# A change to a kernel

A Trainium2 kernel in raw Bass. Each change is traced through the code before it is run; then its result is given, and at the end why.

## The inputs

From the reference program:

~~~python
D_MODEL = 1024
BATCH = 1
SEQ = 256
DEPTH = 2
DEC_BATCH = 8
DEC_SEQ = 1
PAST_LEN = 1024
PAGE_SIZE = 128
PLE_DIM = 256
SSD_EXPAND = 2
SSD_D_INNER = SSD_EXPAND * D_MODEL
SSD_HEADDIM = 64
SSD_HEADS = SSD_D_INNER // SSD_HEADDIM
SSD_GROUPS = 4
SSD_HPG = SSD_HEADS // SSD_GROUPS
SSD_STATE = 128
SSD_CONV = 4
SSD_CHUNK = 128
SSD_CONV_DIM = SSD_D_INNER + 2 * SSD_GROUPS * SSD_STATE
SSD_IN_DIM = SSD_D_INNER + SSD_CONV_DIM + SSD_HEADS
NSA_HEADS = 16
NSA_KV_HEADS = 4
NSA_REP = NSA_HEADS // NSA_KV_HEADS
NSA_HEAD_DIM = D_MODEL // NSA_HEADS
NSA_BLOCK = 64
NSA_TOP_BLOCKS = 16
NSA_WINDOW = 512
NSA_QBLK = 16
NSA_KV_SLOTS = 4
NSA_IN_DIM = NSA_HEADS * NSA_HEAD_DIM + 6 * NSA_KV_HEADS * NSA_HEAD_DIM + 3 * NSA_HEADS
N_EXPERTS = 16
N_EXPERT_GROUPS = 4
EXPERTS_PER_GROUP = N_EXPERTS // N_EXPERT_GROUPS
MOE_TOP_K = 2
D_FF_EXPERT = 512
N_SSD_LAYERS = (DEPTH + 1) // 2
N_NSA_LAYERS = DEPTH // 2
DEEPNORM_ALPHA = (2.0 * DEPTH) ** 0.25
LN_EPS = 1e-5
~~~

The reference program's inputs, by name, type and shape:

~~~text
x_prompt: float32 [1, 256, 1024]
x_sample: float32 [8, 1, 1024]
state_ssm: float32 [1, 8, 32, 64, 128]
state_conv: float32 [1, 8, 3, 3072]
cache_kv: float32 [1, 80, 128, 4, 4, 64]
cache_win: float32 [1, 8, 512, 2, 4, 64]
page_table: int32 [8, 8]
p_prompt: float32 [2, 1, 256, 256]
p_sample: float32 [2, 8, 1, 256]
ssd_w_in: float32 [1, 1024, 5152]
ssd_conv_w: float32 [1, 4, 3072]
ssd_conv_b: float32 [1, 3072]
ssd_dt_bias: float32 [1, 32]
ssd_a_log: float32 [1, 32]
ssd_d: float32 [1, 32]
ssd_norm_g: float32 [1, 2048]
ssd_w_out: float32 [1, 2048, 1024]
nsa_w_in: float32 [1, 1024, 2608]
nsa_pos_w: float32 [1, 2, 64, 4]
nsa_w_out: float32 [1, 1024, 1024]
ln1_g: float32 [2, 1024]
ln1_b: float32 [2, 1024]
ln2_g: float32 [2, 1024]
ln2_b: float32 [2, 1024]
router_w: float32 [1024, 16]
router_bias: float32 [16]
moe_w_gate: float32 [2, 16, 1024, 512]
moe_w_up: float32 [2, 16, 1024, 512]
moe_w_down: float32 [2, 16, 512, 1024]
ple_proj: float32 [2, 256, 1024]
ple_gate: float32 [2, 1024, 1024]
~~~

## The kernel

This version passes the check below. Parts that the changes do not touch are left out, as marked.

~~~python
from contextlib import ExitStack
import numpy as np
import concourse.bass as bass
from concourse import mybir
F32 = mybir.dt.float32
I32 = mybir.dt.int32
ALU = mybir.AluOpType
ACT = mybir.ActivationFunctionType
AX = mybir.AxisListType
P = 128
D = 1024
KD = D // P
SEQ = 256
DB = 8
T = SEQ + DB
# ... lines 16 to 19 left out
JC = CD // P
# ... lines 21 to 25 left out
NE, FF, EG = 16, 512, 4
# ... lines 27 to 37 left out
def trunk(nc, I, O):
    root = ExitStack()
    with root:
        def sem(name):
            return root.enter_context(nc.semaphore(name))
        def keep(name, shape, dt=F32):
            return root.enter_context(nc.sbuf_tensor(name, shape, dt))
# ... lines 45 to 76 left out
        def load_unit(sp, L, n, dst, part=slice(0, CH)):
# ... lines 78 to 104 left out
        router_sems = [sem("r_" + n) for n in ("log", "sig", "turn", "gate", "rank", "slots", "xtr", "xtok", "idx", "tok", "rows", "got", "over", "evac", "row0", "row1")]
        moe_sems = [sem("m_" + n) for n in ("gather", "packed", "gate_half", "gate_up", "silu", "hid", "turned", "ht", "down", "ys", "scatter", "acc")]
# ... lines 107 to 112 left out
        with ExitStack() as ssd:
            def sb(name, shape, dt=F32):
                return ssd.enter_context(nc.sbuf_tensor(name, shape, dt))
# ... lines 116 to 161 left out
            pt = [ssd.enter_context(nc.psum_tensor(f"ss{i}", [P, 512], F32)) for i in range(8)]
# ... lines 163 to 169 left out
            o_done, o_taken, d0, t0 = proj_done, proj_taken, JC + 1, 2 * JC + 1
# ... lines 171 to 193 left out
            with nc.Block() as block:
                @block.sync
                def _(sp):
# ... lines 197 to 231 left out
                    for c in range(3, 9):
# ... lines 233 to 237 left out
                        elif c == 4:
# ... lines 239 to 334 left out
                def _(act):
# ... lines 336 to 339 left out
                    def take_z(j):
                        act.wait_ge(z_done, j + 1)
                        A(zs[:, j, :], z_bank[:, 0:T], ACT.Copy).then_inc(z_taken, 1)
                    def scale_state(t):
                        b, g = t // 4, t % 4
                        act.wait_ge(dec_read, 4 * (t + 1))
                        for j in range(4 * g, 4 * g + 4):
                            last = A(std[b % 4][:, j, :], std[b % 4][:, j, :], ACT.Copy, scale=ex[:, j, DB + b:DB + b + 1])
# ... lines 348 to 368 left out
                    for m in range(1, NT):
# ... lines 370 to 373 left out
                        A(raw[:, m % 2, 3:SEQ + 3], pt[m % 4][:, 0:SEQ], ACT.Copy).then_inc(tile_taken, 1)
                        A(taps[:, j, 3, :], pt[m % 4][:, SEQ:T], ACT.Copy).then_inc(tile_taken, 1)
# ... lines 376 to 422 left out
                    for g in range(NG):
                        act.wait_ge(st_done, g + 1)
                        A(stp[:, 4 * g:4 * g + 4, :], st_bank[g][:].rearrange("p (j n) -> p j n", j=4), ACT.Copy).then_inc(st_taken, 1)
# ... lines 426 to 430 left out
                def _(pe):
# ... lines 432 to 479 left out
                    def turn(n):
                        bk = tr_bank[n % 3]
                        if n == 0:
                            pe.wait_ge(ex_ready, 1)
                        if n >= 3:
                            pe.wait_ge(tr_taken, 1 + n - 2)
                        pe.wait_ge(silu_done, 8 if n < 4 else 8 + 4 * ((n - 4) // 2 + 1))
                        for a in range(4):
                            if n < 2:
                                last = tr(bk[0:DB, a * P:(a + 1) * P], cv[:, JX + NG * n + a, SEQ:T], ident[:])
                            elif n < 4:
                                last = tr(bk[:, a * P:(a + 1) * P], cv[:, JX + a, (n - 2) * P:(n - 1) * P], ident[:])
                            else:
                                last = tr(bk[:, a * P:(a + 1) * P], cv[:, 4 * ((n - 4) // 2) + a, (n % 2) * P:(n % 2 + 1) * P], ident[:])
                        last.then_inc(tr_done, 1)
# ... lines 495 to 540 left out
                    def out_part(m, g):
# ... lines 542 to 550 left out
                        elif m == KD - 1:
# ... lines 552 to 561 left out
                    for m in range(1, NT):
# ... lines 563 to 565 left out
                        elif m == 7:
                            cumulate()
                        elif m == 10:
                            expand()
                        elif m == 12:
                            turn(0)
                            turn(1)
                        elif m == 13:
# ... lines 574 to 576 left out
                        elif m == 14:
                            turn(2)
                            turn(3)
                        elif m in (16, 20, 24):
                            n = 4 + 2 * ((m - 16) // 4)
                            turn(n)
                            turn(n + 1)
# ... lines 584 to 587 left out
                    turn(10)
                    turn(11)
# ... lines 590 to 618 left out
                def _(dve):
# ... lines 620 to 635 left out
                    def take_turn(n):
# ... lines 637 to 640 left out
                        elif n < 4:
# ... lines 642 to 686 left out
                    for m in range(1, NT):
# ... lines 688 to 693 left out
                        elif m == 8:
# ... lines 695 to 699 left out
                        elif m == 11:
# ... lines 701 to 704 left out
                        elif m == 12:
# ... lines 706 to 708 left out
                        elif m == 13:
                            take_turn(0)
                            take_turn(1)
                        elif m == 14:
                            dve.wait_ge(bc_pe, 2)
                            V.tensor_copy(bcdot[:], aux[:, 0:NG * DB].rearrange("p (g b) -> p g b", g=NG)).then_inc(bc_pe, 1)
                        elif m == 15:
                            take_turn(2)
                            take_turn(3)
                        elif m in (17, 21):
# ... lines 719 to 773 left out
                    for m in range(KD):
                        dve.wait_ge(o_done, d0 + m + 1)
# ... lines 776 to 835 left out
        def tail(L, out=None):
            ld_p, e_done, e_sig, e_out, e_proj, e_pre, e_evac = ple_sems
            r_log, r_sig, r_turn, r_gate, r_rank, r_slots, r_xtr, r_xtok, r_idx, r_tok, r_rows, r_got, r_over, r_evac, r_row0, r_row1 = router_sems
            gathered, packed, gu_half, gu_done, silu_ok, hid_ok, turned, ht_ok, down_done, ys_ok, sc_done, acc_ok = moe_sems
            tile3 = [(0, P), (P, P), (SEQ, DB)]
            NF, NP2 = FF // P, NE // 2
            n1, n2, n8 = NP2 * L, 2 * NP2 * L, 8 * NP2 * L
            with ExitStack() as st:
                def sb(name, shape, dt=F32):
                    return st.enter_context(nc.sbuf_tensor(f"{name}{L}", shape, dt))
                ple = sb("ple_projected", [P, KD, T])
                acc = sb("acc", [P, KD, T])
                sgt = mixed[:, 0:NP2 * T].rearrange("p (i t) -> p i t", i=NP2)
                hid = mixed[:, NP2 * T:NP2 * T + FF]
                ht = mixed[:, NP2 * T + FF:NP2 * T + 2 * FF].rearrange("p (f c) -> p f c", f=NF)
# ... lines 851 to 853 left out
                ys = sb("y_slots", [P, D])
# ... lines 855 to 857 left out
                    sb("sel", [P, 3, NE]), sb("cmp", [P, 3, EG, EG, EG]), sb("eq", [P, 3, EG, EG, EG]),
                    sb("rank", [P, 3, NE]), sb("insel", [P, 3, NE]), sb("gs", [P, 3, EG]), sb("best", [P, 3, EG]))
                score, wsum, slot, gover, cmax = sb("score", [P, 3, NE]), sb("wsum", [P, 3]), sb("slot", [P, 3, NE]), sb("gover", [P, 3, NE]), sb("cmax", [1, 1])
                route = sb("token_and_gates", [P, 3, 1 + NE])
                sel1 = sb("slot_onehot", [P, 3, NE * CAP])
                idxf, idxi, gcol = sb("slot_token", [P, NP2]), sb("slot_token_int", [P, NP2], I32), sb("slot_gate", [P, NP2])
                scT = sg[0:NE, 0:T]
                xtok = [xrow[:, 0, :], xrow[:, 1, :], ys[:]]
                over = xrow[:].rearrange("p a b -> p (a b)")
                osg, ohu, gox = over[:, 0:T], over[:, T:2 * T], over[0:NE, 2 * T:3 * T]
                ohid = over[:, 3 * T:(3 + NF) * T].rearrange("p (f t) -> p f t", f=NF)
                rs, sgm = sgt[:, 0:2, :], sgt[:, 2:4, :]
                gb = [st.enter_context(nc.psum_tensor(f"mg{L}{n}", [P, 512], F32)) for n in range(2)]
                hb = [st.enter_context(nc.psum_tensor(f"mh{L}{n}", [P, 512], F32)) for n in range(2)]
                ob = [st.enter_context(nc.psum_tensor(f"mo{L}{n}", [P, 512], F32)) for n in range(4)]
                scaled = sel1[:].rearrange("p q s -> p (q s)")[:, 0:(KD + 1) * (T + 2)].rearrange("p (k t) -> p k t", k=KD + 1)
                log_ev = sg[0:NE, 0:T + 1]
                gate_ev = xg[:].rearrange("p k c -> p (k c)")[:, 0:2 * (T + 2)].rearrange("p (a t) -> p a t", a=2)
                gate_bank = [ob[2], ob[3], ob[0], gb[0], ob[1], gb[1]]
                s_mean, s_cent, s_sq, s_var, s_sqrt, s_rs, s_gc, s_out = ln_sems
                ln_a = Norm(L, 0, xT, acc, rs, gb[0], gb[1], scaled)
                ln_b = Norm(L, 1, acc, xT, rs, hb[0], hb[1], scaled)
# ... lines 880 to 886 stand in the diff
                def overflow(eng, body, first=None, last=None):
                    n = eng.value_load(most[0:1, 0:1], min_val=0, max_val=T)
                    with eng.If(n > CAP):
                        if first is not None:
                            first()
                        with eng.Fori(0, NE) as e:
                            body(e)
                        if last is not None:
                            last()
                with nc.Block() as block:
                    @block.sync
                    def _(sp):
                        load_unit(sp, L, 3 * L, unit(3 * L))
                        sp.wait_ge(gu_half, L + 1)
                        for n in (8, 9):
                            load_unit(sp, L, n, unit(n), slice(0, CH // 2))
                        sp.wait_ge(gu_done, n2 + 1)
                        for n in (8, 9):
                            load_unit(sp, L, n, unit(n), slice(CH // 2, CH))
                        for n in range(10, 6 * NP2 + 2):
                            i, r = (n - 8) // 6, (n - 8) % 6
# ... lines 908 to 914 stand in the diff
                        if L == 1:
                            sp.dma_start(O["win_old"], I["cache_win"][:, 1:, :]).then_inc(win_out, 16)
                        def over_load(e):
                            sp.wait_ge(o_dve, NDV * e + 1)
                            for w, name in enumerate(("moe_w_gate", "moe_w_up", "moe_w_down")):
                                src = I[name][bass.ds(NE * L + e, 1)].rearrange("a p n -> (a p) n")
# ... lines 921 to 927 stand in the diff
                            sp.wait_ge(sc_done, n8 + 8 * NP2)
                            for c in range(2):
                                load_chunk(sp, c, I["nsa_w_in"][c])
                            sp.wait_ge(e_done, 4)
                            load_cmp(sp, 1, page)
                        if out is not None:
                            for m in range(0, KD, 2):
                                sp.wait_ge(e_out, KD * L + m + 2)
                                store(sp, out[:, m:m + 2, :], xT[:, m:m + 2, :])
                    @block.tensor
                    def _(pe):
                        tr, mm = nc.tensor.transpose, nc.tensor.matmul
                        def project(m):
                            if m == 0:
                                pe.wait_ge(ld_p, 32 * L + 32)
                            if m >= 4:
                                pe.wait_ge(e_pre, KD * L + m - 1)
                            for k in range(2):
                                last = mm(p_bank[m][:, 0:T], wple[:, k, m * P:(m + 1) * P], pT[:, k, :], start=k == 0, stop=k == 1)
                            last.then_inc(e_proj, 1)
                        ln_a.pe(pe, between=lambda: project(0))
                        for k in range(KD):
                            ln_a.scaled_ready(pe, k)
                            last = mm(hb[0][0:NE, 0:T + 1], rw[:, k, :], scaled[:, k, 0:T + 1], start=k == 0, stop=k == KD - 1)
                        last.then_inc(r_log, 1)
                        def turn_x(c):
# ... lines 954 to 956 left out
                            elif c >= 2:
# ... lines 958 to 964 left out
                        for q, (t0, n) in enumerate(tile3):
                            last = tr(hb[1][0:n, q * NE:(q + 1) * NE], scT[:, t0:t0 + n], ident[0:NE, 0:NE])
# ... lines 967 to 976 left out
                        for q, (t0, n) in enumerate(tile3):
                            for p in range(q):
                                mm(hb[0][0:n, q * NE:(q + 1) * NE], ones[:, 0:n], insel[:, p, :], start=p == 0, stop=False)
                            mm(hb[0][0:n, q * NE:(q + 1) * NE], tri[0:n, 0:n], insel[0:n, q, :], start=q == 0, stop=True)
                        for q, (t0, n) in enumerate(tile3):
                            last = mm(hb[0][:, 3 * NE:4 * NE], ones[0:n, :], insel[0:n, q, :], start=q == 0, stop=q == 2)
                        last.then_inc(r_rank, 1)
                        def slot_token(i, q, bank, at):
                            n = tile3[q][1]
                            return mm(bank[:, at:at + 1 + NE], sel1[0:n, q, i * P:(i + 1) * P], route[0:n, q, :], start=q == 0, stop=q == 2)
                        project(5)
                        project(6)
                        project(7)
                        pe.wait_ge(r_slots, 6 * L + 2)
                        pe.wait_ge(r_xtok, 6 * L + 6)
                        for a in range(2):
                            for k in range(4):
                                d = 4 * a + k
                                for q, (t0, n) in enumerate(tile3):
                                    last = mm(gb[a][:, k * P:(k + 1) * P], xtok[q][0:n, d * P:(d + 1) * P], sel1[0:n, q, 0:P], start=q == 0, stop=q == 2)
                            last.then_inc(gathered, 1)
                        pe.wait_ge(r_gate, 2 * L + 2)
                        pe.wait_ge(r_slots, 6 * L + 4)
                        for i in range(2):
                            for q in range(3):
                                last = slot_token(i, q, ob[0], i * (1 + NE))
                        last.then_inc(r_idx, 1)
                        def gates_over():
                            pe.wait_ge(e_pre, KD * (L + 1))
                            pe.wait_ge(r_over, 2 * L + 1)
                            for q, (t0, n) in enumerate(tile3):
                                last = tr(ob[2][0:NE, t0:t0 + n], gover[0:n, q, :], ident[0:n, 0:n])
                            last.then_inc(r_got, 1)
# ... lines 1010 to 1017 stand in the diff
                        def landed(n):
                            pe.wait_ge(ld_u[n % 8], unit_value(L, n))
                        def gate(i):
                            if i == 0:
# ... lines 1022 to 1027 stand in the diff
                                if k % 4 == 0:
                                    pe.wait_ge(packed, n2 + 2 * i + k // 4 + 1)
                                for s in range(2):
                                    last = mm(hb[0][s * CAP:(s + 1) * CAP, :], xg[:, k, s * CAP:(s + 1) * CAP],
                                              unit(6 * i + s)[:, k * FF:(k + 1) * FF], start=k == 0, stop=k == KD - 1)
                                if i == 0 and k == 3:
# ... lines 1034 to 1039 stand in the diff
                                if i < NP2 - 2 and k == KD - 2:
# ... lines 1041 to 1047 stand in the diff
                                              unit(6 * i + 2 + s)[:, k * FF:(k + 1) * FF], start=k == 0, stop=k == KD - 1)
# ... lines 1049 to 1056 stand in the diff
                        def down(i):
                            pe.wait_ge(ht_ok, n1 + i + 1)
                            if i >= 1:
                                pe.wait_ge(ys_ok, n2 + 2 * i)
# ... lines 1061 to 1092 stand in the diff
                            mm(gb[0][:, 0:T], ones[0:NE, :], gox, start=True, stop=True).then_inc(o_pe, 1)
                            pe.wait_ge(o_ld, 48 * e + 48)
                            for f in range(NF):
                                if f >= 1:
                                    pe.wait_ge(o_dve, NDV * e + 2 + 2 * f)
                                for w in range(2):
                                    wt = ring[:, 1, w * CH:(w + 1) * CH].rearrange("p (k n) -> p k n", k=KD)
                                    for k in range(KD):
                                        last = mm(hb[w][:, 0:T], wt[:, k, f * P:(f + 1) * P], xT[:, k, :], start=k == 0, stop=k == KD - 1)
                                last.then_inc(o_pe, 1)
                            wt = ring[:, 1, 2 * CH:3 * CH].rearrange("p (k n) -> p k n", k=NF)
                            for d in range(KD):
                                pe.wait_ge(o_dve, NDV * e + 2 + 2 * NF + d)
                                for k in range(NF):
                                    last = mm(ob[0][:, 0:T], wt[:, k, d * P:(d + 1) * P], ohid[:, k, :], start=k == 0, stop=k == NF - 1)
# ... lines 1108 to 1113 stand in the diff
                            if m % 4 == 0:
                                landed(n)
                            if m >= 6:
                                pe.wait_ge(e_evac, KD * L + m - 5)
                            wc = unit(n).rearrange("p (k n) -> p k n", k=KD)
                            for k in range(KD):
                                if m == 0:
                                    ln_b.scaled_ready(pe, k)
                                last = mm(gate_bank[m % 6][:, 0:T + 2], wc[:, k, (m % 4) * P:(m % 4 + 1) * P], scaled[:, k, :], start=k == 0, stop=k == KD - 1)
                            last.then_inc(e_done, 1)
                            if m == 0:
                                pe.wait_ge(ln_total, L + 1)
                                mm(hb[0][:, 0:T], ones[:], rs[:, 0, :], start=True, stop=True).then_inc(s_mean, 1)
                            if m == 2:
                                pe.wait_ge(ln_squares, L + 1)
                                mm(hb[1][:, 0:T], ones[:], rs[:, 1, :], start=True, stop=True).then_inc(s_var, 1)
                    @block.scalar
                    def _(act):
                        A_ = nc.scalar.activation
                        def take_projected(m):
                            act.wait_ge(e_proj, KD * L + m + 1)
                            A_(ple[:, m, :], p_bank[m][:, 0:T], ACT.Copy).then_inc(e_pre, 1)
                        def score_sigmoid():
                            act.wait_ge(r_evac, L + 1)
                            A_(scT, log_ev[:, 0:T], ACT.Sigmoid, bias=log_ev[:, T:T + 1]).then_inc(r_sig, 1)
                        ln_a.act(act, sg[0:1, FF - 1:FF], lambda: take_projected(0), score_sigmoid)
                        for m in range(1, 4):
                            take_projected(m)
                        for c in range(6):
                            t0, n = tile3[c // 2]
                            act.wait_ge(r_xtr, 6 * L + c + 1)
                            A_(xtok[c // 2][0:n, (c % 2) * 512:(c % 2 + 1) * 512], xtr_bank[c][0:n, :], ACT.Copy).then_inc(r_xtok, 1)
                            if c % 2 == 1:
                                act.wait_ge(r_xtok, 6 * L + c + 1)
                                act.dma_start(x_rows[L][t0:t0 + n, :], xtok[c // 2][0:n, :]).then_inc(r_rows, 16)
                        for m in range(4, KD):
                            take_projected(m)
                        def pack(i):
                            for a in range(2):
                                act.wait_ge(gathered, n2 + 2 * i + a + 1)
# ... lines 1154 to 1159 stand in the diff
                            if i >= 1:
                                act.wait_ge(hid_ok, n1 + i)
                            A_(sg[:], hb[0][:], ACT.Silu).then_inc(silu_ok, 1)
                            if i == 0:
                                act.wait_ge(r_got, L + 1)
# ... lines 1165 to 1186 stand in the diff
                        for k in range(KD):
                            act.wait_ge(s_cent, KD * ln_b.use + k + 1)
                            A_(xT[:, k, :], acc[:, k, :], ACT.Square).then_inc(s_sq, 1)
                        act.wait_ge(s_var, ln_b.use + 1)
                        A_(rs[:, 1, :], hb[1][:, 0:T], ACT.Sqrt, scale=1.0 / D, bias=epst[:, 0:1]).then_inc(s_sqrt, 1)
                        A_(sg[0:1, FF - 1:FF], epst[0:1, 0:1], ACT.Sigmoid)
                        for m in range(KD):
                            act.wait_ge(e_evac, KD * L + m + 1)
                            if m >= 2:
                                act.wait_ge(e_out, KD * L + m - 1)
                            A_(sgm[:, m % 2, :], gate_ev[:, m % 2, 0:T], ACT.Sigmoid, bias=gate_ev[:, m % 2, T:T + 1]).then_inc(e_sig, 1)
                            act.wait_ge(s_rs, KD * ln_b.use + m + 1)
                            A_(acc[:, m, :], acc[:, m, :], ACT.Identity, scale=ln_b.g[:, m:m + 1], bias=ln_b.b[:, m:m + 1]).then_inc(s_out, 1)
                    @block.gpsimd
                    def _(pool):
                        for i in range(1, NP2):
                            pool.wait_ge(r_tok, 14 * L + (1 if i == 1 else 2 * (i - 2) + 3))
                            if i == 1:
                                pool.wait_ge(r_rows, 48 * (L + 1))
                            pool.wait_ge(gathered, n2 + max(2, 2 * i - 2))
                            nc.gpsimd.indirect_dma_start(xrow[:, i % 2, :], None, x_rows[L][:, :],
                                                         bass.IndirectOffsetOnAxis(idxi[:, i:i + 1], 0)).then_inc(row[i % 2], 16)
                        G = nc.gpsimd
                        for k in range(1, KD):
                            pool.wait_ge(acc_ok, n8 + 8 * (NP2 - 1) + k + 1)
                            a = acc[:, 0, :] if k == 1 else rs[:, 0, :]
                            if k < KD - 1:
                                pool_step(pool, G.tensor_tensor(rs[:, 0, :], a, acc[:, k, :], ALU.add))
                            else:
                                G.tensor_tensor(rs[:, 0, :], a, acc[:, k, :], ALU.add).then_inc(ln_total, 1)
# ... lines 1217 to 1224 left out
                        for k in range(KD):
                            G.tensor_tensor(acc[:, k, :], acc[:, k, :], scaled[:, KD, 0:T], ALU.mult).then_inc(s_rs, 1)
                    @block.vector
                    def _(dve):
# ... lines 1229 to 1232 left out
                        def scale_logits():
                            dve.wait_ge(r_log, L + 1)
                            V.tensor_tensor(log_ev, hb[0][0:NE, 0:T + 1], scaled[0:NE, KD, 0:T + 1], ALU.mult).then_inc(r_evac, 1)
                        ln_a.dve(dve, scale_logits)
                        dve.wait_ge(r_turn, L + 1)
                        V.tensor_tensor(sel[:, 0:2, :], hb[1][:, 0:2 * NE].rearrange("p (q e) -> p q e", q=2), rbias[:].unsqueeze(1).to_broadcast([P, 2, NE]), ALU.add)
                        dve_step(dve, V.tensor_tensor(sel[0:DB, 2, :], hb[1][0:DB, 2 * NE:3 * NE], rbias[0:DB, :], ALU.add))
# ... lines 1240 to 1245 left out
                        V.tensor_copy(score[:, 0:2, :], hb[1][:, 0:2 * NE].rearrange("p (q e) -> p q e", q=2))
                        V.tensor_copy(score[0:DB, 2, :], hb[1][0:DB, 2 * NE:3 * NE])
# ... lines 1248 to 1271 left out
                        for q0, q1, n in ((0, 2, P), (2, 3, DB)):
                            pk = hb[0][0:n, q0 * NE:q1 * NE].rearrange("p (q e) -> p q e", e=NE)
# ... lines 1274 to 1279 left out
                                                iota64[0:n, :].unsqueeze(1).unsqueeze(1).to_broadcast([n, q1 - q0, e1 - e0, CAP]), ALU.is_equal).then_inc(r_slots, 1)
                        def slot_gates(i, n, bank, at):
                            V.tensor_copy(idxi[:, i:i + n], bank[:, at:at + 17 * n].rearrange("p (i c) -> p i c", c=17)[:, :, 0]).then_inc(r_tok, 1)
                            V.tensor_copy(idxf[:, i:i + n], bank[:, at:at + 17 * n].rearrange("p (i c) -> p i c", c=17)[:, :, 0])
                            for h in range(2):
                                r = slice(64 * h, 64 * h + 64)
                                i1 = V.tensor_copy(gcol[r, i:i + n], bank[r, at + 1 + 2 * i:at + 1 + 2 * i + 19 * n].rearrange("p (i c) -> p i c", c=19)[:, :, h])
                            dve_step(dve, i1)
                        def scatter_gates(i):
                            return V.tensor_scalar(sgt[:, i, :], iotaT[:], idxf[:, i:i + 1], gcol[:, i:i + 1], ALU.is_equal, ALU.mult)
                        onehot(0, 2)
                        onehot(2, 4)
                        for q0, q1, n in ((0, 2, P), (2, 3, DB)):
                            pk = hb[0][0:n, q0 * NE:q1 * NE].rearrange("p (q e) -> p q e", e=NE)
                            i1 = V.tensor_scalar(gover[0:n, q0:q1, :], pk, CAP + 0.5, None, ALU.is_gt)
                        dve_step(dve, V.tensor_reduce(cmax[:], hb[0][0:1, 3 * NE:4 * NE], AX.X, ALU.max))
                        V.tensor_copy(most[:], cmax[:])
                        dve.wait_ge(r_gate, 2 * L + 2)
                        V.tensor_tensor(gover[:, 0:2, :], gover[:, 0:2, :], gates[:, 0:2, :], ALU.mult)
                        V.tensor_tensor(gover[0:DB, 2, :], gover[0:DB, 2, :], gates[0:DB, 2, :], ALU.mult).then_inc(r_over, 1)
                        dve.wait_ge(r_idx, 7 * L + 1)
                        slot_gates(0, 2, ob[0], 0)
                        scatter_gates(0)
# ... lines 1303 to 1322 stand in the diff
                                scatter_gates(i + 2).then_inc(r_tok, 1)
                        def zero_row():
                            V.memset(gox, 0.0).then_inc(o_dve, 1)
                        def over_add(e):
                            dve.wait_ge(o_dve, NDV * e + 1)
                            V.tensor_scalar(gox, gto[:], ident[0:NE, bass.ds(e, 1)], None, ALU.mult).then_inc(o_dve, 1)
                            for f in range(NF):
                                dve.wait_ge(o_act, NF * e + f + 1)
                                V.tensor_tensor(ohu, hb[1][:, 0:T], osg, ALU.mult).then_inc(o_dve, 1)
                                dve.wait_ge(o_dve, NDV * e + 3 + 2 * f)
                                V.tensor_tensor(ohid[:, f, :], gb[0][:, 0:T], ohu, ALU.mult).then_inc(o_dve, 1)
                            for d in range(KD):
                                dve.wait_ge(o_pe, NPE * e + NF + d + 2)
                                V.tensor_tensor(acc[:, d, :], acc[:, d, :], ob[0][:, 0:T], ALU.add).then_inc(o_dve, 1)
# ... lines 1337 to 1345 stand in the diff
                        for k in range(KD):
                            dve.wait_ge(s_gc, KD * ln_b.use + k + 1)
                            V.tensor_tensor(acc[:, k, :], acc[:, k, :], rs[:, 0, :], ALU.subtract).then_inc(s_cent, 1)
                        if L == 0:
                            dve.wait_ge(ld_cmp[cmp_slot(0)], 16 * NPG)
                            for a in range(4):
                                i1 = cmp_multiply(V, 0, a)
                            dve_step(dve, i1)
                        dve.wait_ge(s_sqrt, ln_b.use + 1)
                        V.reciprocal(scaled[:, KD, 0:T], rs[:, 1, :]).then_inc(ln_inv, 1)
                        dve.wait_ge(ln_inv, L + 1)
                        dve_step(dve, V.tensor_tensor(rs[:, 0, :], rs[:, 0, :], scaled[:, KD, 0:T], ALU.mult))
                        def finish(m):
                            dve.wait_ge(e_sig, KD * L + m + 1)
                            dve_step(dve, V.tensor_tensor(sgm[:, m % 2, :], sgm[:, m % 2, :], ple[:, m, :], ALU.mult))
                            dve.wait_ge(s_out, KD * ln_b.use + m + 1)
                            V.tensor_tensor(xT[:, m, :], sgm[:, m % 2, :], acc[:, m, :], ALU.add).then_inc(e_out, 1)
                        for m in range(KD):
                            dve.wait_ge(e_done, KD * L + m + 1)
                            if m >= 2:
                                dve.wait_ge(e_sig, KD * L + m - 1)
                            ev = gate_ev[:, m % 2, :]
# ... lines 1368 to 1373 left out
        with ExitStack() as nsa:
            def sb(name, shape, dt=F32):
                return nsa.enter_context(nc.sbuf_tensor(name, shape, dt))
# ... lines 1377 to 1417 left out
            tile_done, tile_taken, d0, t0 = proj_done, proj_taken, JC + 1 + KD, 2 * JC + 1 + KD
# ... lines 1419 to 1437 left out
            def load_kv(sp, j, page):
                s = KV_SLOT[j]
                for g in range(4):
                    if j < 4:
                        b, table, first = 2 * g + j % 2, "ksel_pages", 4 * (j // 2)
                    elif j < 6:
                        sp.dma_start(kv_buf[s][:, g * 1024:(g + 1) * 1024].rearrange("p (c t) -> p c t", c=2), I["kwin"][2 * g + j - 4]).then_inc(ld_kv[s], 16)
                        continue
                    elif (j - 6) % 3 == 2:
# ... lines 1447 to 1453 left out
            with nc.Block() as block:
                @block.sync
                def _(sp):
# ... lines 1457 to 1482 left out
                    sp.wait_ge(tile_done, d0 + 20)
                    load_kv(sp, 3, page)
                    sp.wait_ge(tile_done, d0 + 21)
# ... lines 1486 to 1523 left out
                def _(pe):
# ... lines 1525 to 1546 left out
                    def turn(u):
                        pe.wait_ge(scaled, 2 * u + 2)
                        if u >= 2:
                            pe.wait_ge(pts_ok, u - 1)
                        elif u == 0:
                            pe.wait_ge(vtok_ok, 2)
                        for a in range(3):
                            last = tr(pt[2 + u % 2][:, a * P:(a + 1) * P], sbuf[:, u % 6, a * P:(a + 1) * P], ident[:])
                        last.then_inc(tr_ok, 1)
                    def values(pair):
                        i, v = pair // 2, pair % 2
                        ob = pt[4 + i % 2]
                        if v == 0:
# ... lines 1560 to 1563 left out
                            mm(ob[:, 0:SEQ], vci[:, i, :], pct[:], start=True, stop=False, skip_group_check=True)
                        pe.wait_ge(pts_ok, 2 * pair + 2)
                        for half in range(2):
                            vw = slice(v * 256 + (2 * (i // 4) + half) * 64, v * 256 + (2 * (i // 4) + half) * 64 + 64)
                            mm(ob[64 * half:64 * half + 64, 0:SEQ], vtok[:, 0, vw], pts[:, half, 0:SEQ], start=False, stop=False, skip_group_check=True)
                        for half in range(2):
                            vw = slice(v * 256 + (2 * (i // 4) + half) * 64, v * 256 + (2 * (i // 4) + half) * 64 + 64)
                            mm(ob[64 * half:64 * half + 64, P:SEQ], vtok[:, 1, vw], pts[:, half, SEQ:3 * P], start=False, stop=v == 1,
# ... lines 1572 to 1610 left out
                    def turn_cmp_values(n):
                        if n == 0:
                            pe.wait_ge(imp_read, 1)
                        elif n == 1:
# ... lines 1615 to 1683 left out
                    for pair in range(NU // 2):
# ... lines 1685 to 1696 left out
                        turn(2 * pair)
# ... lines 1698 to 1717 left out
                        turn(2 * pair + 1)
# ... lines 1719 to 1740 left out
                def _(act):
                    A_ = nc.scalar.activation
# ... lines 1743 to 1749 left out
                    for m in range(NT):
                        if m in (5, 12):
                            load_batch(5 if m == 5 else 7)
                        act.wait_ge(tile_done, d0 + m + 1)
                        if m < KD:
                            A_(qT[:, m, :], pb[m % 8][:, 0:T], ACT.Copy, scale=QS).then_inc(tile_taken, 1)
                        elif m < NT - 1:
                            A_(kvT[:, m - KD, :], pb[m % 8][:, 0:T], ACT.Copy).then_inc(tile_taken, 1)
                        else:
                            A_(gT_[:], pb[m % 8][0:3 * AH, 0:T], ACT.Sigmoid).then_inc(tile_taken, 1)
# ... lines 1760 to 1762 left out
                    def exps(u):
# ... lines 1764 to 1767 left out
                        A_(s[:, 0:P], s[:, 0:P], ACT.Exp, bias=nm[:, u % 6, 0:1], accum_out=sm[:, u % 6, 0:1]).then_inc(ex_done, 1)
                        A_(s[:, P:3 * P], s[:, P:3 * P], ACT.Exp, bias=nm[:, u % 6, 1:2], accum_out=sm[:, u % 6, 1:2]).then_inc(ex_done, 1)
                    def dec_exp(x, n, ready):
                        act.wait_ge(to_exp, ready)
                        A_(x[:], x[:], ACT.Exp, bias=nmx[:, n:n + 1], accum_out=sums[:, n:n + 1]).then_inc(exped, 1)
                    def take_cmp_values(n):
                        act.wait_ge(t_ok, n + 1)
                        A_(vcd[:, 2 * n:2 * n + 2, :].rearrange("p b d -> p (b d)"), dp[n % 2][0:NBP, :], ACT.Copy).then_inc(t_taken, 1)
                    def take_probs(n):
                        act.wait_ge(t_ok, n + 5)
                        A_(ptd[:, 4 * (n + 2) % 12:4 * (n + 2) % 12 + 4, :].rearrange("p a c -> p (a c)"), dp[n % 2][:], ACT.Copy).then_inc(t_taken, 1)
                    exps(0)
                    exps(1)
                    for q in range(QT):
                        act.wait_ge(pre_tr, q + 1)
                        A_(vtok[:, q, :], pt[2 + q][:], ACT.Copy).then_inc(vtok_ok, 1)
# ... lines 1784 to 1786 left out
                    A_(pc[:], pc[:], ACT.Exp).then_inc(cexp, 1)
                    for u in range(NU):
# ... lines 1789 to 1799 left out
                        A_(pts[:, u % 2, :], pt[2 + u % 2][:, 0:3 * P], ACT.Copy).then_inc(pts_ok, 1)
# ... lines 1801 to 1804 left out
                        if u == 30:
                            act.wait_ge(kv_used, 12)
                            A_(od, dp[0][:], ACT.Copy).then_inc(o_head, 1)
# ... lines 1808 to 2083 left out
    I = {n: nc.dram_tensor("in_" + n, a.shape, mybir.dt.from_np(a.dtype), kind="ExternalInput").ap() for n, a in ins.items()}
# ... lines 2085 to 2098 left out
~~~

## The check

Each version is built for the chip and then run in the instruction-level simulator with its race detector on. The run must end, and the outputs must be finite and agree with the reference within bounds. A version can fail by a data race, a semaphore race, a deadlock, NaN or inf, wrong values, a read of memory that it has not written, or a refusal by the build. The simulator fills memory that was never written with NaN and refuses most reads of bytes that still belong to an earlier tile.

## Change 1, to the kernel above

~~~diff
--- before.py
+++ after.py
@@ -880,7 +880,8 @@
                 unit = lambda n: ring[:, (n % 8) // 3, ((n % 8) % 3) * CH:((n % 8) % 3 + 1) * CH] if n % 8 < 6 else (ring_b[:, 0:CH], ring_c[:])[n % 8 - 6]
                 row = [r_row0, r_row1]
                 xtr_bank = [gb[0], gb[1], ob[0], ob[1], gb[0], gb[1]]
-                sc_bank = [ob[0], gb[0], ob[1], gb[1]]
+                sc_bank = [ob[2], ob[3], ob[1], hb[0], hb[1], ob[1], hb[0], hb[1]]
+                last_bank = [gb[0], gb[1], ob[0], ob[1], hb[0], gb[0], gb[1], ob[0]]
                 p_bank = [ob[n] for n in (0, 1, 2, 3, 2, 3, 2, 3)]
                 o_ld, o_dve, o_pe, o_act = over_sems[L]
                 NPE, NDV = 1 + NF + KD, 1 + 2 * NF + KD
@@ -908,7 +909,7 @@
                             if r < 4:
                                 sp.wait_ge(gu_done, n2 + 2 * i + 1 + r // 2)
                             else:
-                                sp.wait_ge(down_done, n1 + i + 1)
+                                sp.wait_ge(down_done, n2 + 2 * i + 2)
                             load_unit(sp, L, n, unit(n))
                         if L == 0:
                             page = [page_number(sp, n) for n in range(2 * NPG)]
@@ -921,7 +922,7 @@
                                 sp.dma_start(ring[:, 1, w * CH:(w + 1) * CH], src).then_inc(o_ld, 16)
                         sp.wait_ge(r_over, 2 * L + 1)
                         sp.wait_ge(gu_done, n2 + 2 * NP2)
-                        sp.wait_ge(down_done, n1 + NP2)
+                        sp.wait_ge(down_done, n2 + 2 * NP2)
                         overflow(sp, over_load)
                         if L == 0:
                             load_cmp(sp, 0, page)
@@ -1010,8 +1011,6 @@
                         def turn_rows(i):
                             pe.wait_ge(row[i % 2], 16 * (4 * L + i // 2 + 1 if i % 2 else 3 * L + i // 2))
                             for a in range(2):
-                                if i >= 2:
-                                    pe.wait_ge(acc_ok, n8 + 8 * (i - 2) + 6 + 2 * a)
                                 for k in range(4):
                                     last = tr(gb[a][:, k * P:(k + 1) * P], xrow[:, i % 2, (4 * a + k) * P:(4 * a + k + 1) * P], ident[:])
                                 last.then_inc(gathered, 1)
@@ -1022,6 +1021,8 @@
                                 pe.wait_ge(r_over, 2 * L + 1)
                             else:
                                 pe.wait_ge(hid_ok, n1 + i)
+                            if i >= 2:
+                                pe.wait_ge(acc_ok, n8 + 8 * (i - 2) + 7)
                             landed(6 * i)
                             landed(6 * i + 1)
                             for k in range(KD):
@@ -1034,6 +1035,8 @@
                                     last.then_inc(gu_half, 1)
                             last.then_inc(gu_done, 1)
                         def up(i):
+                            if i >= 2:
+                                pe.wait_ge(acc_ok, n8 + 8 * (i - 2) + 8)
                             landed(6 * i + 2)
                             landed(6 * i + 3)
                             for k in range(KD):
@@ -1041,7 +1044,7 @@
                                     if i == 0:
                                         pe.wait_ge(r_slots, 6 * L + 6)
                                     else:
-                                        pe.wait_ge(acc_ok, n8 + 8 * (i - 1) + 7)
+                                        pe.wait_ge(r_tok, 14 * L + 2 * i + 2)
                                     slot_token(i + 2, 0, ob[1], T)
                                 for s in range(2):
                                     last = mm(hb[1][s * CAP:(s + 1) * CAP, :], xg[:, k, s * CAP:(s + 1) * CAP],
@@ -1049,8 +1052,6 @@
                             last.then_inc(gu_done, 1)
                         def turn(i):
                             pe.wait_ge(hid_ok, n1 + i + 1)
-                            if i >= 1:
-                                pe.wait_ge(acc_ok, n8 + 8 * (i - 1) + 5)
                             for f in range(NF):
                                 last = tr(ob[0][:, f * P:(f + 1) * P], hid[:, f * P:(f + 1) * P], ident[:])
                             last.then_inc(turned, 1)
@@ -1061,32 +1062,43 @@
                             for s in range(2):
                                 landed(6 * i + 4 + s)
                             for a in range(2):
+                                if i >= 1:
+                                    pe.wait_ge(acc_ok, n8 + 8 * (i - 1) + 1 + a)
                                 for k in range(NF):
                                     for s in range(2):
                                         o = k * D + a * 512
                                         last = mm(ob[2 + a][s * CAP:(s + 1) * CAP, :], ht[:, k, s * CAP:(s + 1) * CAP], unit(6 * i + 4 + s)[:, o:o + 512],
                                                   start=k == 0, stop=k == NF - 1)
-                            last.then_inc(down_done, 1)
-                        def scatter(i):
-                            pe.wait_ge(ys_ok, n2 + 2 * i + 2)
-                            pe.wait_ge(r_tok, 14 * L + min(2 * i + 4, 14))
-                            for d in range(KD):
-                                if 8 * i + d >= 4:
-                                    pe.wait_ge(acc_ok, n8 + 8 * i + d - 3)
-                                mm(sc_bank[d % 4][:, 0:T], ys[:, d * P:(d + 1) * P], sgt[:, i, :], start=True, stop=True).then_inc(sc_done, 1)
+                                last.then_inc(down_done, 1)
+                        def scatter(i, d0=0, d1=KD):
+                            pe.wait_ge(r_tok, 14 * L + max(2, 2 * i))
+                            for d in range(d0, d1):
+                                pe.wait_ge(ys_ok, n2 + 2 * i + (1 + d // 4 if i == NP2 - 1 else 2))
+                                if i == NP2 - 1:
+                                    bank = last_bank[d]
+                                    pe.wait_ge(acc_ok, n8 + 8 * i + d - 4 if d >= 5 else n8 + 8 * (i - 1) + (7 if d == 4 else 6))
+                                else:
+                                    bank = sc_bank[d]
+                                    if d >= 5:
+                                        pe.wait_ge(acc_ok, n8 + 8 * i + d - 2)
+                                mm(bank[:, 0:T], ys[:, d * P:(d + 1) * P], sgt[:, i, :], start=True, stop=True).then_inc(sc_done, 1)
                         for i in range(NP2):
                             gate(i)
-                            if i >= 1:
-                                scatter(i - 1)
                             up(i)
                             if i == 0:
                                 gates_over()
-                            if i < NP2 - 1:
-                                turn_rows(i + 1)
-                            turn(i)
                             if i < NP2 - 2:
                                 slot_token(i + 2, 1, ob[1], T)
                                 slot_token(i + 2, 2, ob[1], T).then_inc(r_idx, 1)
+                            if i < NP2 - 1:
+                                turn_rows(i + 1)
+                            elif i >= 1:
+                                scatter(i - 1, 0, 2)
+                            turn(i)
+                            if i == NP2 - 1:
+                                scatter(i - 1, 2, 5)
+                            elif i >= 1:
+                                scatter(i - 1)
                             down(i)
                         def over_experts(e):
                             pe.wait_ge(o_dve, NDV * e + 2)
@@ -1108,6 +1120,7 @@
                                 last.then_inc(o_pe, 1)
                         overflow(pe, over_experts)
                         pe.wait_ge(r_over, 2 * L + 2)
+                        scatter(NP2 - 2, 5, KD)
                         scatter(NP2 - 1)
                         for m in range(KD):
                             n = 6 * NP2 + m // 4
@@ -1154,6 +1167,15 @@
                                 if i >= 1:
                                     act.wait_ge(gu_done, n2 + 2 * i)
                                 A_(xg[:, 4 * a:4 * a + 4, :].rearrange("p k c -> p (k c)"), gb[a][:], ACT.Copy).then_inc(packed, 1)
+                        def take_y(i, a):
+                            act.wait_ge(down_done, n2 + 2 * i + 1 + a)
+                            if i == 0:
+                                act.wait_ge(r_rows, 48 * (L + 1))
+                            elif i == NP2 - 1 and a == 0:
+                                act.wait_ge(sc_done, n8 + 8 * (i - 1) + 4)
+                            else:
+                                act.wait_ge(sc_done, n8 + 8 * i)
+                            A_(ys[:, a * 512:(a + 1) * 512], ob[2 + a][:], ACT.Copy).then_inc(ys_ok, 1)
                         pack(0)
                         for i in range(NP2):
                             act.wait_ge(gu_done, n2 + 2 * i + 1)
@@ -1165,22 +1187,19 @@
                                 A_(gto[:], ob[2][0:NE, 0:T], ACT.Copy)
                             act.wait_ge(turned, n1 + i + 1)
                             if i >= 1:
-                                act.wait_ge(down_done, n1 + i)
+                                act.wait_ge(down_done, n2 + 2 * i)
                             A_(ht[:].rearrange("p f c -> p (f c)"), ob[0][:], ACT.Copy).then_inc(ht_ok, 1)
                             if i < NP2 - 1:
                                 pack(i + 1)
-                            act.wait_ge(down_done, n1 + i + 1)
-                            if i == 0:
-                                act.wait_ge(r_rows, 48 * (L + 1))
-                            else:
-                                act.wait_ge(sc_done, n8 + 8 * i)
-                            for a in range(2):
-                                A_(ys[:, a * 512:(a + 1) * 512], ob[2 + a][:], ACT.Copy).then_inc(ys_ok, 1)
+                                take_y(i, 0)
+                                take_y(i, 1)
+                        take_y(NP2 - 1, 0)
                         def over_silu(e):
                             for f in range(NF):
                                 act.wait_ge(o_pe, NPE * e + f + 2)
                                 A_(osg, hb[0][:, 0:T], ACT.Silu).then_inc(o_act, 1)
                         overflow(act, over_silu)
+                        take_y(NP2 - 1, 1)
                         for k in range(KD):
                             act.wait_ge(acc_ok, n8 + 8 * (NP2 - 1) + k + 1)
                             A_(scaled[:, k, 0:T], acc[:, k, :], ACT.Copy, scale=ln_b.g[:, k:k + 1]).then_inc(s_gc, 1)
@@ -1303,20 +1322,21 @@
                         scatter_gates(1).then_inc(r_tok, 1)
                         onehot(4, NE)
                         dve_step(dve, V.tensor_scalar(acc[:], xT[:], ALPHA, None, ALU.mult))
-                        def add(i):
-                            for d in range(KD):
+                        def add(i, d0=0, d1=KD):
+                            for d in range(d0, d1):
+                                bank = last_bank[d] if i == NP2 - 1 else sc_bank[d]
                                 dve.wait_ge(sc_done, n8 + 8 * i + d + 1)
                                 if i >= 1:
                                     dve.wait_ge(acc_ok, n8 + 8 * (i - 1) + d + 1)
-                                V.tensor_tensor(acc[:, d, :], acc[:, d, :], sc_bank[d % 4][:, 0:T], ALU.add).then_inc(acc_ok, 1)
+                                V.tensor_tensor(acc[:, d, :], acc[:, d, :], bank[:, 0:T], ALU.add).then_inc(acc_ok, 1)
                         for i in range(NP2):
-                            if i >= 1:
-                                add(i - 1)
                             dve.wait_ge(silu_ok, n1 + i + 1)
                             dve.wait_ge(gu_done, n2 + 2 * i + 2)
                             if i >= 1:
                                 dve.wait_ge(turned, n1 + i)
                             V.tensor_tensor(hid[:], hb[1][:], sg[:], ALU.mult).then_inc(hid_ok, 1)
+                            if i >= 1:
+                                add(i - 1, 0, 5 if i == NP2 - 1 else KD)
                             if i < NP2 - 2:
                                 dve.wait_ge(r_idx, 7 * L + i + 2)
                                 slot_gates(i + 2, 1, ob[1], T)
@@ -1337,9 +1357,10 @@
                         V.tensor_copy(scaled[:, 0:KD, T:T + 1], ln_b.b.unsqueeze(2))
                         V.tensor_scalar(scaled[:, 0:KD, T + 1:T + 2], ln_b.g.unsqueeze(2), -1.0, None, ALU.mult)
                         V.memset(scaled[:, KD, T:T + 2], 1.0)
-                        dve.wait_ge(acc_ok, n8 + 8 * (NP2 - 1))
+                        dve.wait_ge(acc_ok, n8 + 8 * (NP2 - 2) + 5)
                         overflow(dve, over_add, zero_row, lambda: dve.wait_ge(o_dve, 1 + NDV * NE))
                         V.memset(cmax[:], 0.0).then_inc(r_over, 1)
+                        add(NP2 - 2, 5, KD)
                         add(NP2 - 1)
                         dve.wait_ge(s_mean, ln_b.use + 1)
                         dve_step(dve, V.tensor_scalar(rs[:, 0, :], hb[0][:, 0:T], 1.0 / D, None, ALU.mult))
~~~

### Trace

1. The diff in order, with NP2 = 8 expert pairs.
   - Bank lists: `sc_bank` becomes ob2, ob3, ob1, hb0, hb1, ob1, hb0, hb1. `last_bank` is new: gb0, gb1, ob0, ob1, hb0, gb0, gb1, ob0.
   - Sync: the `down_done` thresholds are doubled.
   - `turn_rows`, `turn`: `acc_ok` waits removed. `gate`, `up`: `acc_ok` waits added. The slot token wait becomes `r_tok`.
   - `down`: increments per half, waits on `acc_ok` per half. `scatter`: takes a range, with new waits. The PE loop is reordered, and scatter(6) d=5..7 moves behind the overflow.
   - ACT: `take_y` is split, and its last half comes after the overflow.
   - DVE: `add` moves behind `hid`, and add(6) is split at 5.

2. Counts per layer. `down_done` is 2 per pair, base n2 = 16L, 16 in all. Sync waits for 2i+2 before replacing units 6i+4 and 6i+5, and for 16 before overflow loads. ACT waits for 2i before `ht`, so both halves of down(i-1) have read it. `ys_ok` stays at 16, `sc_done` and `acc_ok` at 64. scatter(6) gives 2+3+3 = 8 and add(6) gives 5+3 = 8. All thresholds agree.

3. First trips. PE i=0: gate, up with slot_token(2,0), gates_over, tokens 1 and 2, turn_rows(1), turn(0), down(0). DVE: hid(0), slot_gates(2), scatter_gates(2), giving `r_tok` 4. PE i=1: up(1) waits for `r_tok` 2·1+2 = 4. Does that protect the ob1 read of slot_gates(2)? The increment to 4 comes from scatter_gates(2), behind `dve_step`, after that read. It holds.

4. Ob1 on a middle trip, i=4. up(4) waits for `r_tok` 10, which DVE trip 3 raises after add(2) and slot_gates(5), so every old read of ob1 has ended. The three token matmuls all come before scatter(3). Scatter writes columns 0:264 and the token lies at 264:281. Its `start=True` clears bits and not data, as the Trainium skill's PSUM page states, and the token group is already closed.
   Could slot_gates(6) read ob1 while scatter(3) d=2 or d=5 writes it? DVE finishes add(3) first, and that waits for every `sc_done` of scatter(3). The bank is quiet by then.

5. At i=6 no token is made, but slot_gates(7) from DVE trip 5 reads ob1, and scatter(5) waits only for `r_tok` 10. Is that read ordered with scatter(5) d=2? turn(6), ahead of it on PE, waits for `hid_ok` 7, and hid(6) follows slot_gates(7) on DVE. The same wait covers the earlier add d=5 of ob1. Closed.

6. Hb0 and hb1. scatter(i-1) d=3,4 follow turn(i), whose `hid_ok` i+1 means `silu` has read hb0 and hid has read hb1. d=5,6,7 wait for `acc_ok` 8j+3, 8j+4, 8j+5 (j is the scattered pair), the adds of d=2,3,4 on ob1, hb0, hb1. gate(i) waits for 8(i-2)+7, the d=6 read of hb0. up(i) waits for +8, the d=7 read of hb1. scatter(i-2) ran in trip i-1, so i>=2 is the right start.

7. Ob2 and ob3. scatter(i-1) d=0,1 wait for `ys_ok` 2(i-1)+2, so both halves are evacuated. down(i) waits for `acc_ok` 8(i-1)+1+a, add d=a, before each half. take_y(i,0) may read ob2 while PE writes ob3, a different bank. gates_over's ob2 is read by ACT before `ht_ok` 1, which down(0) awaits.

8. Removed waits. Gb is no longer a scatter bank in the loop. turn_rows(i+1) overwrites gb after gate(i) waited for both `packed` counts of pair i. Ob0 was read by the `ht` copy, and down(i-1) waited for that `ht_ok`.

9. Gates and `ys`. sgt[2] is ready at `r_tok` 6, sgt[j] at 2(j-2)+4 = 2j. scatter(2) waits for 4, which scatter_gates(2) makes in DVE trip 0: 2·0+4 = 4, so the first figure was wrong and 2j is right. j=0,1 use 2, j=7 uses 14. take_y(i) waits for `sc_done` 8i, after scatter(i-1). take_y(7,0) waits for 52: scatter(6) d=0..3, precisely the readers of columns 0:512. d=4..7 read 512:1024, replaced only by take_y(7,1) after `sc_done` 56.

10. Tail on PE: scatter(6,0,2) uses ob2 and ob3 after `ys_ok` 14. turn(7), then scatter(6,2,5) on ob1, hb0, hb1. down(7) waits for `acc_ok` 49 and 50. DVE waits for 53 before the overflow, so the adds of the first five have read their banks. The overflow uses gb0, hb0, hb1 and ob0. Ob3 still holds the undrained half and is not written there. `acc` chunks 5..7 have add(5) only, and addition of the rest comes later, after the closing `o_dve` wait. The sum is complete in either branch.

11. Last scatter. d=0..3 wait for `acc_ok` 54, covering ob1's last reader, add(6) d=5. d=4 waits for 55, hb0's d=6. d=5,6,7 wait for 57, 58, 59, the adds that read gb0, gb1, ob0. Overflow reads of gb0, hb0 and ob0 end before `r_over` 2L+2. `ys_ok` is 15 for d<4 and 16 above. The later gate m=0 writes ob2, after both evacuations. Its k=7 needs scaled chunk 7, hence `acc_ok` 64, so ob0 and the others are free for m=2 onward. Gpsimd's overwrite of sgt[0] waits for `acc_ok` 58, long after scatter(0).

12. Is there a cycle? PE down(i) needs add(i-1) d=0,1, which needs hid(i) and scatter(i-1), both earlier on their queues. scatter(i-1) needs take_y(i-1), which needs down(i-1) and scatter(i-2). pack(i+1) precedes take_y(i) and needs turn_rows(i+1), issued before turn(i). The row DMA for i+1 needs slot_gates(i+1) of DVE trip i-1, whose scatter(i-2) and token precede. ACT's take_y(7,1) comes after its overflow and needs scatter(6) d=7, which needs DVE's `r_over`, and that needs only `acc_ok` 53 and overflow work. scatter(7) d=4 then needs `ys_ok` 16. No loop appears.

13. Operands keep their shapes: PSUM is read by ACT and DVE only, and each matmul stays inside one bank. No allocation grows.

14. The forecast is a pass. The riskiest access is scatter d=2 into ob1 beside slot gates. The `hid_ok` wait in `turn` and DVE's order of add before slot_gates close it. The remaining doubt is the left-out lines and the large number of transitive orderings.

Verdict before the run: it passes the check (chance of passing: 85 in 100).

### Result

The version passed the check.

## Why change 1 passed

A near version failed with a data race:

~~~text
PsumBankConflict: PSUM bank conflict (core 0): PE WRITE(mo03) and the earlier Activation READ(mo03) both use PSUM bank 7, partitions 0-31, and nothing orders them: the earlier instruction is Activation instruction #421 and engine PE is only synchronized with Activation instructions through #420.
Prior Instruction I-4438 : ACT Activation wait:S[m_scatter]>=48 out=[dt.float32@y_slots0_set+512:[[1024, 128], [1, 512]]] in=[dt.float32@mo03_set:[[512, 128], [1, 512]], 0, 1, 0] func=ActivationFunctionType.Copy  update:S[m_ys]++1
[cut]
~~~

From that version to this one:

~~~diff
--- before.py
+++ after.py
@@ -1074,5 +1074,5 @@
                             pe.wait_ge(r_tok, 14 * L + max(2, 2 * i))
                             for d in range(d0, d1):
-                                pe.wait_ge(ys_ok, n2 + 2 * i + 1 + d // 4)
+                                pe.wait_ge(ys_ok, n2 + 2 * i + (1 + d // 4 if i == NP2 - 1 else 2))
                                 if i == NP2 - 1:
                                     bank = last_bank[d]
~~~

The tightest place is scatter of pair 6. On the last trip PE issues `scatter(i - 1, 0, 2)` before `turn(i)`, and `sc_bank` now puts d=0 and d=1 in ob[2] and ob[3], the banks `take_y` reads.

The near version waited for `n2 + 2 * i + 1 + d // 4`, which is 13 for i=6, L=0. That proves only `take_y(6, 0)`. `take_y(6, 1)` waits for `sc_done` 48 and reads ob[3]. The message names exactly this: PE WRITE(mo03) against an Activation READ(mo03) with `wait:S[m_scatter]>=48`, with PE synchronized only through #420, one instruction short of #421.

The passing line waits for `n2 + 2 * i + 2` for every pair except 7, which is 14 for i=6, L=0, so both halves are read before ob[3] is written. Earlier pairs had cover even in the near version: their scatter follows `turn(i)`, whose `hid_ok` implies silu(i), queued on ACT behind `take_y(i - 1, 1)`. Pair 7 may keep `1 + d // 4`, because d=0..3 in `last_bank` are gb[0], gb[1], ob[0], ob[1], and they read only the first half of `ys`.

The rule, from the message and the Trainium skill's PSUM page, is that two engines on one bank and quadrant must be ordered.

The trace in hindsight. Step 7 decided it: d=0,1 wait for "`ys_ok` 2(i-1)+2, so both halves are evacuated", which is the near version's missing order. The trace did not single it out. Step 14 called ob1 the riskiest access. The near run shows that ob3 on the last trip, before `turn(7)`, was a thin place too.

Step 9 has one false figure: "sgt[2] is ready at `r_tok` 6". The value is 4: two increments before the loop, then two in DVE trip 0. The same step corrects it.

The other thresholds recount correctly, including 52, 53, 54, 55 and 57 to 59. The pass settles the doubt about the left-out lines and transitive orderings for the simulator only. A chip was not run.

To carry over. When a change gives a matmul's output a bank that another engine still evacuates in halves, check that the wait counts the half holding that bank, not only the half holding the matmul's input, above all on a trip where the matmul is issued before the wait that covered it elsewhere.
